# A change to a kernel

A Trainium2 kernel in raw Bass. Each change is traced through the code before it is run; then its result is given, and at the end why.

## The inputs

From the reference program:

~~~python
D_MODEL = 1024
BATCH = 1
SEQ = 256
DEPTH = 2
GRID_W = 64
CTX_LEN = 256
N_EVEN = (DEPTH + 1) // 2
N_ODD = DEPTH // 2
EPS = 1e-6
ROPE_HEAD_DIM = 64
ROPE_FREQS = ROPE_HEAD_DIM // 4
ROPE_BASE = 10000.0
SC_WIDTH = D_MODEL // 2
DA_HEADS = 4
DA_HEAD_DIM = ROPE_HEAD_DIM
DA_V_DIM = 2 * DA_HEAD_DIM
DA_QK_WIDTH = DA_HEADS * 2 * DA_HEAD_DIM
DA_WIDTH = DA_HEADS * DA_V_DIM
Q_BLOCK = 128
EVEN_SPLITS = (SC_WIDTH, 2 * SC_WIDTH, 3 * SC_WIDTH, 3 * SC_WIDTH + DA_QK_WIDTH, 3 * SC_WIDTH + 2 * DA_QK_WIDTH)
EVEN_IN = 3 * SC_WIDTH + 2 * DA_QK_WIDTH + DA_WIDTH
EVEN_OUT = SC_WIDTH + DA_WIDTH
POOL_WINDOWS = (2, 4, 8, 16)
POOL_RADII = tuple(w // 2 for w in POOL_WINDOWS)
POOL_GROUPS = 4
POOL_WIDTH = D_MODEL // 2
POOL_GROUP_DIM = POOL_WIDTH // POOL_GROUPS
RET_HEADS = 4
RET_QK_DIM = ROPE_HEAD_DIM
RET_V_DIM = 2 * RET_QK_DIM
RET_QK_WIDTH = RET_HEADS * RET_QK_DIM
RET_WIDTH = RET_HEADS * RET_V_DIM
RET_CHUNK = 128
ODD_OUT = POOL_WIDTH + RET_WIDTH
TOP_K = 4
def setup_inputs(seed=0):
    out = dict(first_inputs(seed))
    for name, value in second_inputs(seed + 1).items():
        if name != "x":
            out[name + "_2"] = value
    return out
def setup_inputs(seed=0):
    import zlib
    import numpy as np
    out = dict(_drawn_inputs(seed))
    spreads = {}
    factors = {'da_q_norm': 5.52,
     'da_k_norm': 4.811,
     'da_lq1': 7.666,
     'da_lk1': 8.0,
     'da_lq2': 6.449,
     'da_lk2': 8.0,
     'da_subln_g': 2.728,
     'pool_scale': 3.641,
     'ret_gn_g': 6.269,
     'ffn_conv_b': 8.0,
     'g_post_mix_2': 2.937,
     'attn_norm_w_2': 2.945,
     'hgrn_lb_2': 3.703,
     'hgrn_norm_w_2': 6.402,
     'g_post_ffn_2': 4.393,
     'b_router_2': 4.231,
     'b_gu_2': 8.0,
     'b_down_2': 8.0}
    for name, (base, spread) in spreads.items():
        noise = np.random.default_rng([zlib.crc32(name.encode()), seed]).standard_normal(out[name].shape)
        drawn = base * np.exp(spread * noise) if base else spread * noise
        out[name] = __import__('jax').numpy.asarray(drawn.astype(out[name].dtype))
    for name, factor in factors.items():
        out[name] = (out[name] * factor).astype(out[name].dtype)
    return out
~~~

## The kernel

This version passes the check below. Parts that the changes do not touch are left out, as marked.

~~~python
from contextlib import ExitStack
import numpy as np
import concourse.bass as bass
from concourse import mybir
ALU = mybir.AluOpType
ACT = mybir.ActivationFunctionType
AX = mybir.AxisListType
F32 = mybir.dt.float32
I32 = mybir.dt.int32
P = 128
D = 1024
DC = D // P
S = 256
T2 = 512
FFN = 2816
FC = FFN // P
EPS = 1e-6
LAM0 = 0.2
NE = 32
# ... lines 20 to 25 stand in the diff
VEC = [("cin", 16), ("c2", 8), ("mod_b0", 48), ("mod_b1", 48), ("mod_b2", 48),
       ("n1_0", 8), ("n2_0", 8), ("n1_1", 8), ("n2_1", 8), ("scw", 12), ("qg", 1), ("kg", 1),
       ("lq1", 1), ("lk1", 1), ("lq2", 1), ("lk2", 1), ("subln", 1),
       ("pscale", 4), ("decf", 4), ("decb", 4), ("gng", 1),
       ("fcw_0", 66), ("fcw_1", 66), ("fcb_0", 22), ("fcb_1", 22),
       ("gpm", 8), ("gqm", 8), ("anw", 4), ("hlb", 8), ("hnw", 4), ("gpf", 8), ("gqf", 8),
# ... lines 32 to 36 left out
def offsets(spec):
    at, out = 0, {}
# ... lines 39 to 42 left out
VOFF, NV = offsets(VEC)
TOFF, NT = offsets(TAB)
# ... lines 45 to 80 left out
def program(nc, xin, vec, tab, late, brouter, mod_w, ev_w_in, ev_w_out, od_w_in, od_w_out, pool_w,
            ffn_w_up, ffn_w_down, w_ada, w_in2, w_out2, w_router, w_gu, w_down, out):
    with ExitStack() as ctx:
        def sb(name, shape, dt=F32):
            return ctx.enter_context(nc.sbuf_tensor(name, shape, dt))
        def sem(name):
            return ctx.enter_context(nc.semaphore(name))
        wring = sb("wring", [P, RING, SLOT])
        xT = sb("xT", [P, DC, T2])
        hT = sb("hT", [P, DC, T2])
        big = sb("big", [P, 24, T2])
        tmp = sb("tmp", [P, 6, T2])
# ... lines 93 to 103 left out
        bank = [ctx.enter_context(nc.psum_tensor(f"bank{i}", [P, 512], F32)) for i in range(8)]
        def V(name, a=0, b=None):
            at, n = VOFF[name]
            return vecs[:, at + a:at + (n if b is None else b)]
        def V1(name, i=0):
            return V(name, i, i + 1)
        def C(name, a=0, b=None):
            at, n = TOFF[name]
# ... lines 112 to 127 left out
        bank_free = [sem(f"bank_free{i}") for i in range(8)]
        w_full = [sem(f"w_full{i}") for i in range(RING)]
        w_used = sem("w_used")
        names = {}
        def G(name):
            if name not in names:
                names[name] = sem(name)
            return names[name]
        turn = {}
# ... lines 137 to 142 stand in the diff
            return bank[b]
        def freed(eng, key):
            b, n = turn[key]
            eng.wait_ge(bank_free[b], n + 1)
        def release(ins, key):
            ins.then_inc(bank_free[turn[key][0]], 1)
        block = ctx.enter_context(nc.Block())
        def colsrc(w, c0, n=256, k0=0, k1=8):
            return (w[128 * k0:128 * k1, c0:c0 + n].rearrange("(k p) n -> p k n", p=P), (k1 - k0) * n)
        UNITS = [(h, qt) for h in range(4) for qt in range(4)]
        A2 = [(0, (0, 2, 4, 6)), (0, (1, 3, 5, 7)), (1, (0, 2)), (1, (1, 3)), (1, (4, 6)), (1, (5, 7))]
        NORM = [(0, 0, T2), (0, 3, T2), (1, 0, T2), (1, 3, S), (2, 0, S), (2, 3, S)]
# ... lines 155 to 213 left out
        gate = big[:, 13, 64:128].rearrange("p (t e) -> p t e", t=2)
# ... lines 215 to 218 left out
        cum = big[:, 13, 384:416]
        rt = big[:, 13, 416:512]
        le = big[:, 14, 0:NE]
        le2 = big[:, 14, NE:2 * NE]
        col = big[:, 14, 2 * NE:2 * NE + 3]
# ... lines 224 to 229 stand in the diff
                for j in range(2)}
        IN_NORM = {1: (1, 5), 2: (2, 0), 3: (2, 3), 4: (2, 4)}
        MOD_ORDER = [(m, part) for m in range(3) for part in range(6)]
        @block.tensor
        def _(pe):
            pending = [0]
            def mm(o, l, r, start, stop, inc=None):
                ins = pe.matmul(o, l, r, start=start, stop=stop, skip_group_check=True)
                if inc is not None:
                    ins.then_inc(inc, 1)
                elif pending[0]:
                    ins.then_inc(w_used, 1)
                    pending[0] -= 1
                return ins
            def claim(key, b=None):
                if b is None:
                    b = ringbank[0] % 4
                    ringbank[0] += 1
                turn[key] = (b, turns[b])
                if turns[b]:
                    pe.wait_ge(bank_free[b], turns[b])
# ... lines 251 to 260 stand in the diff
                bk, fl = claim(key)
                for i, s in enumerate(srcs):
                    waits(i)
                    last = i == len(srcs) - 1
                    mm(bk[:, 0:s.shape[-1]], mat, s, i == 0, last, fl if last else None)
            def norm(n):
                T = NORM[n][2]
                stat(("stat", n), ones, [hT[:, c, 0:T] for c in range(DC)],
                     lambda c: pe.wait_ge(G("x_squared"), DC * n + c + 1))
                if n in IN_NORM:
                    modulation(*IN_NORM[n])
            seen = [0]
            def hwait(n, c):
                if DC * n + c + 1 > seen[0]:
                    seen[0] = DC * n + c + 1
                    pe.wait_ge(G("h_ready"), seen[0])
            def modulation(m, part):
                w = (mod_w[0], mod_w[1], w_ada[0])[m].rearrange("(p t) n -> p t n", t=8)
                bk, fl = claim(("mr", m, part), 7)
                for s in range(4):
                    ws = slot((w[:, 2 * s:2 * s + 2, D * part:D * part + D], 2048)).rearrange("p (k n) -> p k n", k=2)
                    for k in range(2):
                        t = 2 * s + k
                        for g in range(4):
                            mm(bk[32 * g:32 * g + 32, 0:256], cs[:, t, :], ws[:, k, 256 * g:256 * g + 256],
                               t == 0, t == 7, fl if t == 7 and g == 3 else None)
                    done()
            def turn_rows(m, part):
                freed(pe, ("mr", m, part))
                bk, fl = claim(("mod", m, part), 6 if m == 0 else 7)
                for i in range(2):
                    ins = pe.transpose(bk[:, P * i:P * i + P], rows[:, part % 2, P * i:P * i + P], ident)
                ins.then_inc(fl, 1)
            def project(keys, src, n, T, wait=True, first=0, tok0=0):
                ws = slot(src).rearrange("p (k n) -> p k n", k=8)
                for cc, key in enumerate(keys):
                    bk, fl = claim(key)
                    for k in range(DC):
                        if wait:
                            hwait(n, k)
                        mm(bk[:, 0:T], ws[:, k, P * cc:P * cc + P], hT[:, k, tok0:tok0 + T],
                           k == 0, k == DC - 1, fl if k == DC - 1 else None)
                done()
            def project_rows(tag, w, c0, n, tiles, cols=range(2)):
                for s in cols:
                    ws = slot(colsrc(w, c0 + 256 * s)).rearrange("p (k n) -> p k n", k=8)
                    for tt in tiles:
                        bk, fl = claim((tag, s, tt))
                        for k in range(DC):
                            hwait(n, k)
# ... lines 311 to 317 stand in the diff
                    for g in range(ng):
                        k0, k1 = 8 * g, min(8 * g + 8, len(srcs))
                        ws = slot(colsrc(w, 256 * pair, 256, k0, k1)).rearrange("p (k n) -> p k n", n=256)
                        for cc in range(2):
                            for k in range(k0, k1):
                                if pair == 0 and cc == 0:
                                    waits(k)
# ... lines 325 to 330 stand in the diff
                norm(n)
                for jj in range(FC // 2):
                    project([("fa", l, 2 * jj + i) for i in range(2)], colsrc(ffn_w_up[l], 256 * jj), n, T)
                    project([("fb", l, 2 * jj + i) for i in range(2)], colsrc(ffn_w_up[l], FFN + 256 * jj), n, T)
                    if jj == 0:
# ... lines 336 to 341 stand in the diff
            modulation(0, 0)
            turn_rows(0, 0)
            modulation(0, 1)
            turn_rows(0, 1)
            bk, fl = claim("lam")
            pe.wait_ge(G("lam_prod"), 1)
            mm(bk[:, 0:2], ones[0:64, :], sm[0:64, 0:2], True, True, fl)
# ... lines 349 to 394 left out
            def fill(u, held):
                ws = held.rearrange("p (k n) -> p k n", k=8)
# ... lines 397 to 407 left out
            for u in range(len(UNITS) + 2):
                if u < len(UNITS):
                    scores(u)
                    if u == 0:
                        held = slot(colsrc(win, 2560 + 256))
                    elif u >= 4 and u % 2 == 0:
                        part, j = FILL[u]
                        held = slot(colsrc(win, 512 * part + P * j))
                    fill(u, held)
                    if u == 3 or (u >= 4 and u % 2):
                        done()
                if u in MOD_U:
                    modulation(1, MOD_U.index(u))
                if u - 1 in MOD_U:
                    turn_rows(1, MOD_U.index(u - 1))
                if 1 <= u <= len(UNITS):
                    turn_p(u - 1)
                if u >= 2:
# ... lines 426 to 434 stand in the diff
            turn_rows(*IN_NORM[2])
            project([("rq", 0), ("rq", 1)], colsrc(win, 512), 2, S)
            project_rows("v1", win, 1024, 2, range(4))
            for i in range(4):
                key = ("rk", i) if i < 2 else ("rq", i - 2)
                freed(pe, key)
                bk, fl = claim(("rrot", i))
                mm(bk[:, 0:S], rotm, RK[i][:, 0:S] if i < 2 else RQ[i - 2], True, True, fl)
# ... lines 443 to 476 left out
            ws = slot((pool_w[0].rearrange("g c d -> c g d"), 512))
# ... lines 478 to 515 left out
            def a_pv(pair):
# ... lines 517 to 520 left out
                for i in range(len(hs)):
                    for kt in range(qt + 1):
                        for u, (bk, fl) in zip(pair, bks):
                            h = A2[u][1][i]
                            q0 = 64 * (h % 2)
                            at = P * (i * (qt + 1) + kt)
                            last = i == len(hs) - 1 and kt == qt
# ... lines 528 to 590 left out
            contract("wo2", w_out2[0], CAT2, S, lambda k: pe.wait_ge(G("cat2"), k + 1))
# ... lines 592 to 605 left out
            for k in range(DC):
                s = k % 4
                hwait(5, k)
# ... lines 609 to 634 left out
            mm(bk[:, 0:2 * (MAXB + 1)], ones, diag, True, True, fl)
            pe.wait_ge(G("gates"), 1)
            bk, fl = claim("gt")
            for tt in range(2):
                mm(bk[0:NE, P * tt:P * tt + P], gate[:, tt, :], ident, tt == 0, tt == 1, fl if tt else None)
            freed(pe, ("bd", 1))
            freed(pe, "gt")
            for i in range(4):
                bk, fl = claim(("acc", i), i)
                for c in (2 * i, 2 * i + 1):
# ... lines 645 to 654 stand in the diff
                    ins.then_inc(inc, 1)
            def halves(bk, i):
                return bk[CAP * i:CAP * i + CAP, :]
            def kchunk(x, k):
                at = P * (k % 4) + CAP * (k // 4)
                return x[:, at:at + CAP]
            def gather(sels, inc):
                pe.wait_ge(G("m_sel"), sels)
                for tt in range(2):
                    for i in range(2):
                        last = tt == 1 and i == 1
                        xmm(halves(bank[7], i), SEL[:, tt, :], H2[:, tt, T2 * i:T2 * i + T2], tt == 0, tt == 1,
                            G("m_rows") if last else inc if (tt == 0 and i == 0) else None)
# ... lines 668 to 671 left out
            def bias():
# ... lines 673 to 675 left out
            def gate_up(ts, e, first=None):
                for t in ts:
                    ws = wslot(t, e)
# ... lines 679 to 687 left out
            def down(e):
                for s in range(4):
                    ws = wslot(GUC + s, e).rearrange("p (j n) -> p j n", j=2)
                    for j in range(2):
                        k = 2 * s + j
                        for i in range(2):
                            last = j == 1 and i == 1
# ... lines 695 to 703 left out
            for b in range(4, 8):
                pe.wait_ge(bank_free[b], turns[b])
# ... lines 706 to 756 left out
        def _(act):
            chain = [0]
            def link(ins):
                chain[0] += 1
                ins.then_inc(G("act_chain"), 1)
                act.wait_ge(G("act_chain"), chain[0])
            def A(o, i, f, **kw):
                return act.activation(o, i, f, **kw)
# ... lines 765 to 772 left out
            def norm_root(n, ready):
                m, part, T = NORM[n]
                if n in (0, 2, 4):
                    logs()
                for c in range(DC):
                    ready(c)
                    A(hT[:, c, 0:T], xT[:, c, 0:T], ACT.Square).then_inc(G("x_squared"), 1)
                rstd(("stat", n), tmp[:, 0, 0:T], D, T).then_inc(G("rstd"), 1)
            def norm_affine(n):
                m, part, T = NORM[n]
                act.wait_ge(G("gsc"), n + 1)
                for c in range(DC):
                    act.wait_ge(G("x_scaled"), DC * n + c + 1)
                    for hf in range(T // S):
                        ins = A(hT[:, c, S * hf:S * hf + S], hT[:, c, S * hf:S * hf + S], ACT.Identity,
                                scale=gsc[:, n, c, hf:hf + 1], bias=modv[:, m, 8 * part + c, hf:hf + 1])
                    ins.then_inc(G("h_ready"), 1)
                if n in IN_NORM:
                    take_rows(*IN_NORM[n])
            def norm(n, ready):
                norm_root(n, ready)
                norm_affine(n)
            def ffn(l, T):
                for j in range(FC):
                    bk = full(act, ("fa", l, j))
                    if j >= 4:
                        freed(act, ("fb", l, j - 4))
                    A(tmp[:, j % 4, 0:T], bk[:, 0:T], ACT.Identity, scale=V1(f"fcw_{l}", FC + j),
                      bias=V1(f"fcb_{l}", j)).then_inc(G("ffn_mid"), 1)
                    if j % 2:
# ... lines 803 to 808 stand in the diff
                if i >= 2:
                    full(act, ("mod", *MOD_ORDER[i - 2]))
                release(A(rows[:, part % 2, :], bk[:, 0:256], ACT.Copy), ("mr", m, part))
            act.dma_start(vecs[:, :], vec).then_inc(G("vecs_in"), 16)
            act.dma_start(tabs[:, :], tab).then_inc(G("tabs_in"), 16)
            act.wait_ge(G("vecs_in"), 16)
            act.wait_ge(G("cs_zero"), 1)
            A(cs[:, :, 0:2], V("cin").rearrange("p (t w) -> p t w", w=2), ACT.Silu)
            A(cs[:, :, 2], V("c2"), ACT.Silu).then_inc(G("cond"), 1)
# ... lines 818 to 827 left out
            def qk_rstd(c):
                if c >= 2:
                    act.wait_ge(G("qk_norm"), c - 1)
                rstd(("qks", c), tmp[:, 2 + c % 2, :], 64, T2).then_inc(G("qk_rstd"), 1)
# ... lines 832 to 846 left out
            def exps(u):
# ... lines 848 to 852 left out
                for m in range(2):
                    bk = full(act, ("s", u, m))
                    release(A(tmp[:, 2 * (u % 2) + m, 0:w], bk[:, 0:w], ACT.Exp, scale=0.125,
                              bias=sm[:, 8 + 8 * (u % 2) + m:9 + 8 * (u % 2) + m],
# ... lines 857 to 882 left out
                if u >= 2:
                    copy_o(u - 2)
            freed(act, ("o", len(UNITS) - 1))
            full(act, ("g", 0, 3))
            for h in range(4):
                A(hT[:, h, :], Oh(h), ACT.Square).then_inc(G("o_squared"), 1)
# ... lines 889 to 895 stand in the diff
            link(A(sm[:, 24:32], sm[:, 24:32], ACT.Copy, scale=-1.0))
            def decay(h):
                if h:
                    act.wait_ge(G("rd_done"), h)
                else:
                    act.wait_ge(G("dist"), 1)
                A(RD[h], DISTF, ACT.Exp, scale=sm[:, 24 + h:25 + h])
                A(EXPB, DISTB, ACT.Exp, scale=sm[:, 28 + h:29 + h]).then_inc(G("decays"), 1)
            decay(0)
            for i in range(2):
                bk = full(act, ("rk", i))
                release(A(RK[i], bk[:, :], ACT.Copy), ("rk", i))
# ... lines 908 to 956 left out
            for h in range(4):
# ... lines 958 to 961 left out
                A(CAT2[4 + h], CAT2[4 + h], ACT.Exp, scale=-1.0).then_inc(G("exp_b"), 1)
# ... lines 963 to 967 left out
            def a_exp(u):
# ... lines 969 to 972 left out
                for i in range(len(hs)):
                    ins = A(tmp[:, u % 4, w * i:w * i + w], tmp[:, u % 4, w * i:w * i + w], ACT.Exp,
                            bias=st[:, i:i + 1], accum_out=st[:, 4 + i:5 + i])
# ... lines 976 to 1043 left out
            norm(5, lambda c: act.wait_ge(G("x_mixed"), c + 1))
# ... lines 1045 to 1051 left out
            for tt in range(2):
                act.wait_ge(G("neg_top"), tt + 1)
                A(rt[:, 32 * tt:32 * tt + 32], lg[:, tt, :], ACT.Exp, bias=sm[:, 104 + tt:105 + tt]).then_inc(G("gate_exp"), 1)
# ... lines 1055 to 1057 left out
            def take_rows_x(n):
                act.wait_ge(G("m_rows"), n)
                A(XS, bank[7][:, :], ACT.Copy).then_inc(G("m_rows_out"), 1)
            def sig(n):
                act.wait_ge(G("m_glu_in"), n)
                A(SI, GL, ACT.Sigmoid, scale=1.702).then_inc(G("m_sig"), 1)
            def take_act(n):
                act.wait_ge(G("m_at"), n)
                A(AC, bank[6][:, :], ACT.Copy).then_inc(G("m_ac"), 1)
            def take_g(n):
                act.wait_ge(G("m_gt"), n)
                A(SGT, bank[7][:, 0:S], ACT.Copy).then_inc(G("m_sgt"), 1)
# ... lines 1070 to 1083 left out
            for c in range(DC):
                A(hT[:, c, 0:S], bank[c // 2][:, S * (c % 2):S * (c % 2) + S], ACT.Square).then_inc(G("fin_sq"), 1)
            act.wait_ge(G("fin_stat"), 1)
            link(A(tmp[:, 0, 0:S], bank[4][:, 0:S], ACT.Ln, scale=1.0 / D, bias=C("eps")))
            A(tmp[:, 0, 0:S], tmp[:, 0, 0:S], ACT.Exp, scale=-0.5).then_inc(G("fin_rstd"), 1)
        @block.vector
        def _(dve):
            chain = [0]
            v = dve
            def link(ins):
                chain[0] += 1
                ins.then_inc(G("dve_chain"), 1)
                dve.wait_ge(G("dve_chain"), chain[0])
            def TT(o, a, b, op):
                return v.tensor_tensor(o, a, b, op)
            def TS(o, a, s1, s2, op0, op1=None):
                return v.tensor_scalar(o, a, s1, s2, op0, op1) if op1 is not None else v.tensor_scalar(o, a, s1, None, op0)
            def STT(o, a, s1, b, op0, op1):
                return v.scalar_tensor_tensor(o, a, s1, b, op0, op1)
            MUL, ADD, SUB = ALU.mult, ALU.add, ALU.subtract
            def modulation(m, part):
                w = 2 if m < 2 else 1
                key = ("mod", m, part)
                bk = full(dve, key)
                mv = modv[:, m, 8 * part:8 * part + 8, :].rearrange("p (g i) w -> p g i w", i=2)
                bs = V(f"mod_b{m}", 8 * part, 8 * part + 8).rearrange("p (g i) -> p g i", i=2)
                tr = bk[:, 0:256].rearrange("p (i g w) -> p g i w", i=2, g=4)
                for x in range(w):
                    ins = TT(mv[:, :, :, x], tr[:, :, :, 2 if m == 2 else x], bs, ADD)
                release(ins, key)
                if part % 3 == 1:
                    freed(dve, key)
                    gain = (("n1_0", "n2_0"), ("n1_1", "n2_1"), ("gpm", "gpf"))[m][part // 3]
                    STT(gsc[:, 2 * m + part // 3, :, 0:w], modv[:, m, 8 * part:8 * part + 8, 0:w], 1.0,
                        V(gain).unsqueeze(2).to_broadcast([P, DC, w]), ADD, MUL).then_inc(G("gsc"), 1)
            def norm(n):
                T = NORM[n][2]
                dve.wait_ge(G("rstd"), n + 1)
                for c in range(DC):
                    TT(hT[:, c, 0:T], xT[:, c, 0:T], tmp[:, 0, 0:T], MUL).then_inc(G("x_scaled"), 1)
            def residual(tag, m, part, T):
                for c in range(DC):
                    bk = full(dve, (tag, c))
                    for hf in range(T // S):
                        ins = STT(xT[:, c, S * hf:S * hf + S], bk[:, S * hf:S * hf + S],
                                  modv[:, m, 8 * part + c, hf:hf + 1], xT[:, c, S * hf:S * hf + S], MUL, ADD)
                    release(ins, (tag, c))
            def seg(ap, T):
                return ap[:, 0:T].rearrange("p (g s) -> p g s", s=S)
            def ffn(l, T):
                for j in range(FC):
                    t = seg(tmp[:, j % 4, :], T)
                    bk = seg(full(dve, ("fa", l, j)), T)
                    dve.wait_ge(G("ffn_mid"), FC * l + j + 1)
                    link(STT(t[:, :, 1:S], bk[:, :, 0:S - 1], V1(f"fcw_{l}", j), t[:, :, 1:S], MUL, ADD))
                    release(STT(t[:, :, 0:S - 1], bk[:, :, 1:S], V1(f"fcw_{l}", 2 * FC + j), t[:, :, 0:S - 1],
                                MUL, ADD), ("fa", l, j))
                    if j % 2:
                        for i in (j - 1, j):
                            bk = full(dve, ("fb", l, i))
                            dve.wait_ge(G("ffn_silu"), FC * l + i + 1)
                            release(TT(big[:, i, 0:T], tmp[:, i % 4, 0:T], bk[:, 0:T], MUL), ("fb", l, i))
# ... lines 1146 to 1151 stand in the diff
            TT(sm[0:64, 1:2], V("lq2")[0:64], V("lk2")[0:64], MUL).then_inc(G("lam_prod"), 1)
            TT(sm[:, 32:36], V("hlb", 0, 4), V("hlb", 4, 8), SUB).then_inc(G("lb_diff"), 1)
            dve.wait_ge(G("tabs_in"), 16)
            norm(0)
            modulation(0, 0)
            modulation(0, 1)
            freed(dve, "lam")
            TS(sm[:, 4:5], sm[:, 2:3], sm[:, 3:4], LAM0, SUB, ADD).then_inc(G("lam"), 1)
            def qk_norm(c):
                dve.wait_ge(G("qk_rstd"), c + 1)
                STT(big[:, c, :], big[:, c, :], V("qg") if c < 4 else V("kg"), tmp[:, 2 + c % 2, :],
                    MUL, MUL).then_inc(G("qk_norm"), 1)
            def turn_pairs(x, t, key):
# ... lines 1165 to 1185 left out
            def att_p(u):
# ... lines 1187 to 1194 left out
                STT(e0, e0, sm[:, o + 4:o + 5], e1, MUL, SUB).then_inc(G("att_p"), 1)
            def conv_gates(part, j):
                cx, y = big[:, 20 + j, :], Yc(j)
                if part == 2:
# ... lines 1199 to 1203 left out
                    yy, cc = seg(y, T2), seg(cx, T2)
# ... lines 1205 to 1210 left out
            for u in range(len(UNITS) + 1):
# ... lines 1212 to 1217 left out
                if u - 1 in MOD_U:
                    modulation(1, MOD_U.index(u - 1))
            for h in range(4):
                dve.wait_ge(G("o_rstd"), h + 1)
                link(STT(Oh(h), Oh(h), V("subln"), tmp[:, h, :], MUL, MUL))
# ... lines 1223 to 1229 stand in the diff
                s_ = slice(S * kt, S * kt + S)
                TS(DISTF[:, s_], C("rbase"), -128.0 * kt, 0.0, ADD, ALU.max)
                TS(MASKF[:, s_], C("rbase"), -128.0 * kt, 0.0, ADD, ALU.is_ge)
                TS(MASKB[:, s_], C("rbase"), -128.0 * kt, 0.0, ADD, ALU.is_le)
                link(TS(DISTB[:, s_], C("rbase"), -1.0, 128.0 * kt, MUL, ADD))
                TS(DISTB[:, s_], DISTB[:, s_], 0.0, None, ALU.max)
                c_ = slice(T2 + S * kt, T2 + S * kt + S)
                TS(DISTF[:, c_], C("rbase"), 256.0 - 128.0 * kt, None, ADD)
                ins = TS(DISTB[:, c_], C("rbase"), -1.0, 256.0 + 128.0 * kt, MUL, ADD)
            ins.then_inc(G("dist"), 1)
            modulation(*IN_NORM[2])
            for h in range(4):
# ... lines 1242 to 1244 left out
                TT(RD[h], RD[h], EXPB, ADD).then_inc(G("rd_done"), 1)
# ... lines 1246 to 1259 left out
            for g, r in enumerate((1, 2, 4, 8)):
# ... lines 1261 to 1267 left out
                TT(RCAT[g], w_, RCAT[g], SUB).then_inc(G("pooled"), 1)
            for h in range(4):
                dve.wait_ge(G("ro_rstd"), h + 1)
                link(STT(RO[h], RO[h], V("gng"), RS[h], MUL, MUL))
                TT(RCAT[4 + h], RO[h], RG[h], MUL).then_inc(G("ro_normed"), 1)
# ... lines 1273 to 1279 left out
            TS(sm[:, 36:40], sm[:, 32:36], -1.0, 1.0, MUL, ADD).then_inc(G("lb_rest"), 1)
            norm(4)
            dve.wait_ge(G("lb_rest"), 1)
            for h in range(4):
                freed(dve, ("frg", h))
                TS(KD[h], KE[h], sm[:, 36 + h:37 + h], sm[:, 32 + h:33 + h], MUL, ADD).then_inc(G("forget"), 1)
# ... lines 1286 to 1290 left out
            for h in range(4):
# ... lines 1292 to 1294 left out
                TT(KD[h].rearrange("p (n c) -> p n c", c=HC), b3[:, :, HC - 1:HC].to_broadcast([P, S // HC, HC]), b3,
                   SUB).then_inc(G("scanned"), 1)
# ... lines 1297 to 1316 left out
            def a_p(u):
# ... lines 1318 to 1323 left out
                TT(t, t, st[:, 0:n].unsqueeze(2).to_broadcast([P, n, w]), MUL).then_inc(G("a_p"), 1)
# ... lines 1325 to 1366 left out
            TT(pgain, V("gqm"), modv[:, 2, 16:24, 0], MUL).then_inc(G("pgain"), 1)
# ... lines 1368 to 1371 left out
            for h in range(4):
# ... lines 1373 to 1375 left out
                TT(CAT2[4 + h], OR[h], GR[h], MUL).then_inc(G("cat2"), 1)
            dve.wait_ge(G("post_rstd"), 1)
            for c in range(DC):
                link(TT(Y2[c], Y2[c], tmp[:, 0, 0:S], MUL))
                TT(xT[:, c, 0:S], xT[:, c, 0:S], Y2[c], ADD).then_inc(G("x_mixed"), 1)
# ... lines 1381 to 1428 left out
            for tt in range(2):
                dve.wait_ge(G("gate_exp"), tt + 1)
                link(v.tensor_tensor_reduce(out=gate[:, tt, :], in0=rt[:, 32 * tt:32 * tt + 32], in1=msk[:, tt, :],
                                            scale=1.0, scalar=0.0, op0=MUL, op1=ADD,
# ... lines 1433 to 1458 left out
            def take_x(n):
                dve.wait_ge(G("m_x"), n)
                v.tensor_copy(XG, bank[7][:, :]).then_inc(G("m_xg"), 1)
            def activate(n):
                dve.wait_ge(G("m_glu"), n)
                TS(GL, bank[4][:, :], 7.0, None, ALU.min).then_inc(G("m_glu_in"), 1)
                dve.wait_ge(G("m_lin"), n)
                TS(LI, bank[5][:, :], 7.0, -7.0, ALU.min, ALU.max).then_inc(G("m_lin_in"), 1)
                dve.wait_ge(G("m_glu_in"), n)
                dve.wait_ge(G("m_lin_in"), n)
                STT(LI, LI, 1.0, GL, ADD, MUL).then_inc(G("m_prod"), 1)
                dve.wait_ge(G("m_prod"), n)
                dve.wait_ge(G("m_sig"), n)
                TT(AV, LI, SI, MUL).then_inc(G("m_act"), 1)
            def take_y(n):
                dve.wait_ge(G("m_y"), n)
                v.tensor_copy(YK, bank[6][:, :]).then_inc(G("m_yk"), 1)
# ... lines 1476 to 1496 left out
            TT(fgain, V("gqf"), modv[:, 2, 40:48, 0], MUL)
# ... lines 1498 to 1502 left out
            for c in range(DC):
                link(STT(YF[c], bank[c // 2][:, S * (c % 2):S * (c % 2) + S], fgain[:, c:c + 1], tmp[:, 0, 0:S], MUL, MUL))
                TT(xT[:, c, 0:S], xT[:, c, 0:S], YF[c], ADD).then_inc(G("x_final"), 1)
        @block.sync
        def _(sp):
# ... lines 1508 to 1526 stand in the diff
                c = sp.value_load(itab[0:1, 1, bass.ds(e - 1, 1)], min_val=0, max_val=MAXB - 2)
                for s in range(RING):
                    sp.wait_ge(G("moe_used"), c * RING + (s + 1))
                    src = (w_gu[0, bass.ds(e, 1), P * s:P * s + P, :].rearrange("a p n -> p (a n)") if s < GUC else
                           w_down[0, bass.ds(e, 1), 256 * (s - GUC):256 * (s - GUC) + 256, :].rearrange(
                               "a (j p) n -> p j (a n)", p=P))
                    load(n0 + s, src, SLOT)
            for c in range(DC):
                sp.wait_ge(G("x_final"), c + 1)
                sp.dma_start(out[P * c:P * c + P, :], xT[:, c, 0:S]).then_inc(G("stored"), 16)
            sp.wait_ge(G("stored"), 16 * DC)
def columns(a):
    return np.asarray(a).reshape(-1, P).T
def kernel(**inputs):
# ... lines 1541 to 1564 left out
    tab, late = tables()
# ... lines 1566 to 1573 left out
    args = [nc.dram_tensor("in_" + n, a.shape, mybir.dt.from_np(a.dtype), kind="ExternalInput").ap()
            for n, a in arrays.items()]
    args.append(nc.dram_tensor("out_x", (D, S), F32, kind="ExternalOutput").ap())
# ... lines 1577 to 1579 left out
~~~

## The check

Each version is built for the chip and then run in the instruction-level simulator with its race detector on. The run must end, and the outputs must be finite and agree with the reference within bounds. A version can fail by a data race, a semaphore race, a deadlock, NaN or inf, wrong values, a read of memory that it has not written, or a refusal by the build. The simulator fills memory that was never written with NaN and refuses most reads of bytes that still belong to an earlier tile. The race detector takes semaphore waits and drains, with what follows from them, as order. Queue order serves between TensorE's matmuls and transposes, except in the row-tile case below; on another engine it does not order a compute instruction's write after an earlier compute instruction's read, whatever the distance. It also counts as data races, when nothing orders them, two engines on one PSUM bank and 32-partition quadrant, reads included; two matmuls from different row tiles of one tiling mode into one bank and quadrant; and two Pool instructions in which different Q7 cores both read or both write the same 16 partitions, the cores being counted from each operand's start partition. A wait on an engine's compute instruction covers its earlier compute instructions. Most reads of SBUF or PSUM bytes last written under another tensor's name are refused, padding included.

## Change 1, to the kernel above

~~~diff
--- before.py
+++ after.py
@@ -20,6 +20,7 @@
 CAP = 64
 MAXB = S * 4 // CAP + NE
 RING = 12
+NARROW = 7
 SLOT = 2048
 GUC = 8
 HC = 32
@@ -137,6 +138,15 @@
         turns = [0] * 8
         ringbank = [0]
         stream = []
+        places = []
+        ring_now = [RING]
+        ring_use = [[0, -1] for _ in range(RING)]
+        def place():
+            i = min(range(ring_now[0]), key=lambda i: ring_use[i][1])
+            uses, last = ring_use[i]
+            ring_use[i] = [uses + 1, len(places)]
+            places.append((i, uses, last))
+            return i, uses
         def full(eng, key):
             b, n = turn[key]
             eng.wait_ge(bank_full[b], n + 1)
@@ -224,6 +234,23 @@
         diag = big[:, 15, 0:2 * (MAXB + 1)]
         LP = GL[:, 0:S]
         pgain = sm[:, 112:120]
+        NPAIR = FC
+        HSUM = [wring[:, NARROW + i // 2, 1024 * (i % 2):1024 * (i % 2) + 1024].rearrange("p (k s) -> p k s", k=4)
+                for i in range(4)]
+        WSUM = [wring[:, NARROW + 2 + i, :].rearrange("p (t k n) -> p t k n", t=4, k=4) for i in range(2)]
+        PART = [[wring[:, NARROW + 4, 768 * i + S * x:768 * i + S * x + S] for x in range(3)] for i in range(2)]
+        COUT = [tmp[:, 4:6, :], big[:, 22:24, :]]
+        PRODUCTS = {}
+        order = 0
+        for i in range(NPAIR + 1):
+            for name in ("first", "b22", "t2", "t1", "b21", "t3", "t4"):
+                who = i - 1 if name == "b22" else i
+                if 0 <= who < NPAIR:
+                    order += 1
+                    PRODUCTS[who, name] = order
+        def pair_banks(i):
+            return [bank[4 * (i % 2) + x][:, 0:S] for x in range(4)]
+        PAIR_SLOT = {}
         MOE = {}
         MOD_U = (3, 5, 9, 13, 15)
         FILL = {4 + 6 * pr + 2 * i + j: (part, 2 * pr + j) for pr in range(2) for i, part in enumerate((1, 2, 0))
@@ -251,10 +278,10 @@
                 turns[b] += 1
                 return bank[b], bank_full[b]
             def slot(src):
-                n = len(stream)
                 stream.append(src)
-                pe.wait_ge(w_full[n % RING], 16 * (n // RING + 1))
-                return wring[:, n % RING, :]
+                i, uses = place()
+                pe.wait_ge(w_full[i], 16 * (uses + 1))
+                return wring[:, i, :]
             def done():
                 pending[0] += 1
             def stat(key, mat, srcs, waits):
@@ -311,7 +338,7 @@
                             mm(bk[:, 0:256], hT[:, k, P * tt:P * tt + P], ws[:, k, :],
                                k == 0, k == DC - 1, fl if k == DC - 1 else None)
                     done()
-            def contract(tag, w, srcs, T, waits):
+            def contract(tag, w, srcs, T, waits, behind=None):
                 ng = (len(srcs) + 7) // 8
                 for pair in range(4):
                     b2 = [claim((tag, 2 * pair + cc)) for cc in range(2)]
@@ -325,6 +352,8 @@
                                 last = k == len(srcs) - 1
                                 mm(b2[cc][0][:, 0:T], ws[:, k - k0, P * cc:P * cc + P], srcs[k],
                                    k == 0, last, b2[cc][1] if last else None)
+                                if behind and pair == 0 and cc == 0 and k == 3:
+                                    behind()
                         done()
             def ffn(l, T):
                 n = 1 + 2 * l
@@ -336,6 +365,64 @@
                         turn_rows(*IN_NORM[n])
                 contract(("dn", l), ffn_w_down[l], [big[:, j, 0:T] for j in range(FC)], T,
                          lambda j: freed(pe, ("fb", l, j)))
+            def ffn_seven():
+                norm(1)
+                for b in range(8):
+                    if turns[b]:
+                        pe.wait_ge(bank_free[b], turns[b])
+                own = {}
+                def product(i, name, o, mats, movs, start=False):
+                    for k in range(4):
+                        mm(o, mats[k], movs[k], start and k == 0, k == 3, G("st_prod") if k == 3 else None)
+                def weights(ws, kh, nh):
+                    return [ws[:, 4 * kh + k, P * nh:P * nh + P] for k in range(4)]
+                def sums(i, t):
+                    return [WSUM[i % 2][:, t, k, :] for k in range(4)]
+                def moving(kh, th):
+                    return [hT[:, 4 * kh + k, S * th:S * th + S] for k in range(4)]
+                def hsum(x):
+                    return [HSUM[x][:, k, :] for k in range(4)]
+                def late():
+                    last_product(NPAIR - 1)
+                def last_product(i):
+                    pe.wait_ge(G("st_c22"), i + 1)
+                    product(i, "b22", pair_banks(i)[2], weights(own[i], 1, 1), hsum(3))
+                    done()
+                for i in range(NPAIR):
+                    x0, x1, y0, y1 = pair_banks(i)
+                    PAIR_SLOT[i] = len(stream)
+                    own[i] = slot(colsrc(ffn_w_up[0], FFN * (i % 2) + 256 * (i // 2))).rearrange("p (k n) -> p k n", k=8)
+                    if i >= 2:
+                        pe.wait_ge(G("st_out"), i - 1)
+                        pe.wait_ge(G("st_c11"), i - 1)
+                    if i == 0:
+                        for k in range(4):
+                            hwait(1, k)
+                    product(i, "first", x0, weights(own[i], 0, 0), moving(0, 0), True)
+                    if i:
+                        last_product(i - 1)
+                    if i == 0:
+                        for k in range(4, 8):
+                            hwait(1, k)
+                        pe.wait_ge(G("st_hsum"), 1)
+                    pe.wait_ge(G("st_wsum"), i + 1)
+                    product(i, "t2", x1, sums(i, 1), hsum(1), True)
+                    product(i, "t1", y0, sums(i, 0), hsum(0), True)
+                    pe.wait_ge(G("st_p1"), i + 1)
+                    product(i, "b21", x0, weights(own[i], 1, 0), moving(1, 0))
+                    pe.wait_ge(G("st_u2"), i + 1)
+                    if i == 0:
+                        pe.wait_ge(G("st_hsum"), 3)
+                    product(i, "t3", x1, sums(i, 2), hsum(2))
+                    product(i, "t4", y1, sums(i, 3), moving(1, 1), True)
+                ring_now[0] = RING
+                PAIR_SLOT["back"] = len(places) - 1
+                for i in range(NARROW, RING):
+                    ring_use[i][1] = PAIR_SLOT["back"]
+                pe.wait_ge(G("st_out"), NPAIR - 1)
+                pe.wait_ge(G("st_c11"), NPAIR - 1)
+                contract(("dn", 0), ffn_w_down[0], [big[:, j, :] for j in range(FC)], T2,
+                         lambda j: pe.wait_ge(G("st_act"), j + 1), late)
             pe.wait_ge(G("tabs_in"), 16)
             norm(0)
             pe.wait_ge(G("cond"), 1)
@@ -426,9 +513,12 @@
                     pv(u - 2)
             for h in range(4):
                 stat(("os", h), ones, [hT[:, h, :]], lambda i: pe.wait_ge(G("o_squared"), h + 1))
+            ring_now[0] = NARROW
+            PAIR_SLOT["free"] = max(ring_use[i][1] for i in range(NARROW, RING)) + 1
             contract("wo0", ev_w_out[0], [Yc(j) for j in range(4)] + [Oh(h) for h in range(4)], T2,
                      lambda k: freed(pe, ("g", 0, k)) if k < 4 else pe.wait_ge(G("o_normed"), k - 3))
-            ffn(0, T2)
+            ffn_seven()
+            turn_rows(*IN_NORM[1])
             norm(2)
             win = od_w_in[0]
             project([("rk", 0), ("rk", 1)], colsrc(win, 768), 2, T2)
@@ -645,10 +735,12 @@
                     mm(bk[:, S * (c % 2):S * (c % 2) + S], BD[:, P * c:P * c + P], GT, c % 2 == 0, True)
             base = len(stream)
             MOE["slot0"] = base
+            for s in range(RING):
+                place()
             def wslot(s, e):
-                n = base + s
-                pe.wait_ge(w_full[n % RING], e * 16 + 16 * (n // RING + 1))
-                return wring[:, n % RING, :]
+                i, uses, last = places[base + s]
+                pe.wait_ge(w_full[i], e * 16 + 16 * (uses + 1))
+                return wring[:, i, :]
             def xmm(o, l, r, start, stop, inc=None):
                 ins = pe.matmul(o, l, r, start=start, stop=stop, skip_group_check=True)
                 if inc is not None:
@@ -803,6 +895,35 @@
                         for i in (j - 1, j):
                             freed(act, ("fa", l, i))
                             A(tmp[:, i % 4, 0:T], tmp[:, i % 4, 0:T], ACT.Silu).then_inc(G("ffn_silu"), 1)
+            def ffn_seven():
+                for i in range(NPAIR + 1):
+                    if i < NPAIR:
+                        act.wait_ge(G("st_prod"), PRODUCTS[i, "first"])
+                        if i >= 2:
+                            act.wait_ge(G("st_c22"), i - 1)
+                        A(PART[i % 2][0], pair_banks(i)[0], ACT.Copy).then_inc(G("st_p1"), 1)
+                    jj = (i - 1) // 2
+                    if i % 2:
+                        act.wait_ge(G("st_out"), i)
+                        act.wait_ge(G("st_c11"), i)
+                        for c in range(2):
+                            j = 2 * jj + c
+                            if j >= 4:
+                                act.wait_ge(G("st_act"), j - 3)
+                            A(tmp[:, j % 4, :], COUT[0][:, c, :], ACT.Identity, scale=V1("fcw_0", FC + j),
+                              bias=V1("fcb_0", j)).then_inc(G("ffn_mid"), 1)
+                    if i < NPAIR:
+                        act.wait_ge(G("st_prod"), PRODUCTS[i, "b21"])
+                        if i >= 2:
+                            if i % 2:
+                                act.wait_ge(G("st_act"), 2 * jj)
+                            else:
+                                act.wait_ge(G("st_conv"), i // 2)
+                        A(COUT[i % 2][:, 0, 0:S], pair_banks(i)[0], ACT.Copy).then_inc(G("st_c11"), 1)
+                    if i % 2:
+                        act.wait_ge(G("st_conv"), jj + 1)
+                        for j in (2 * jj, 2 * jj + 1):
+                            A(tmp[:, j % 4, :], tmp[:, j % 4, :], ACT.Silu).then_inc(G("ffn_silu"), 1)
             def take_rows(m, part):
                 bk = full(act, ("mr", m, part))
                 i = MOD_ORDER.index((m, part))
@@ -889,7 +1010,7 @@
             for h in range(4):
                 rstd(("os", h), tmp[:, h, :], P, T2).then_inc(G("o_rstd"), 1)
             norm(1, lambda c: freed(act, ("wo0", c)))
-            ffn(0, T2)
+            ffn_seven()
             norm(2, lambda c: freed(act, (("dn", 0), c)))
             act.dma_start(xT[:, 2:DC, S:T2], late.rearrange("p (k s) -> p k s", s=S)).then_inc(G("late_loaded"), 16)
             link(A(sm[:, 24:32], vecs[:, VOFF["decf"][0]:VOFF["decf"][0] + 8], ACT.Exp))
@@ -1146,6 +1267,77 @@
                     if j == 1:
                         modulation(*IN_NORM[1 + 2 * l])
                 residual(("dn", l), l, 5, T)
+            def ffn_seven():
+                def weight_sums(i):
+                    at, uses, last = places[PAIR_SLOT[i]]
+                    ws = wring[:, at, :].rearrange("p (k n) -> p k n", k=8)
+                    b11, b12, b21, b22 = ws[:, 0:4, 0:P], ws[:, 0:4, P:], ws[:, 4:8, 0:P], ws[:, 4:8, P:]
+                    t1, t2, t3, t4 = (WSUM[i % 2][:, t] for t in range(4))
+                    dve.wait_ge(w_full[at], 16 * (uses + 1))
+                    if i >= 2:
+                        dve.wait_ge(G("st_prod"), PRODUCTS[i - 2, "t4"])
+                    link(TT(t1, b12, b11, SUB))
+                    link(TT(t2, b22, t1, SUB))
+                    TT(t3, b22, b12, SUB)
+                    TT(t4, t2, b21, SUB).then_inc(G("st_wsum"), 1)
+                def hidden_sums():
+                    for k in range(4):
+                        dve.wait_ge(G("h_ready"), DC + 5 + k)
+                        link(TT(HSUM[0][:, k, :], hT[:, k, S:T2], hT[:, 4 + k, S:T2], ADD))
+                        ins = TT(HSUM[1][:, k, :], HSUM[0][:, k, :], hT[:, k, 0:S], SUB)
+                    ins.then_inc(G("st_hsum"), 1)
+                    TT(HSUM[2], hT[:, 0:4, 0:S], hT[:, 0:4, S:T2], SUB).then_inc(G("st_hsum"), 1)
+                    dve.wait_ge(G("st_hsum"), 1)
+                    TT(HSUM[3], hT[:, 4:8, 0:S], HSUM[1], SUB).then_inc(G("st_hsum"), 1)
+                def u2(i):
+                    p1, q2, q3 = PART[i % 2]
+                    dve.wait_ge(G("st_p1"), i + 1)
+                    dve.wait_ge(G("st_prod"), PRODUCTS[i, "t2"])
+                    TT(q2, pair_banks(i)[1], p1, ADD).then_inc(G("st_u2"), 1)
+                def lower(i):
+                    x0, x1, y0, y1 = pair_banks(i)
+                    p1, q2, q3 = PART[i % 2]
+                    dve.wait_ge(G("st_prod"), PRODUCTS[i, "t3"])
+                    link(TT(q3, x1, p1, ADD))
+                    TT(COUT[i % 2][:, 1, S:T2], y0, q3, ADD).then_inc(G("st_c22"), 1)
+                    dve.wait_ge(G("st_prod"), PRODUCTS[i, "t4"])
+                    TT(COUT[i % 2][:, 0, S:T2], q3, y1, SUB)
+                def upper(i):
+                    dve.wait_ge(G("st_prod"), PRODUCTS[i, "b22"])
+                    TT(COUT[i % 2][:, 1, 0:S], pair_banks(i)[2], PART[i % 2][1], ADD).then_inc(G("st_out"), 1)
+                def convolve(jj):
+                    for c in range(2):
+                        j = 2 * jj + c
+                        t, co = seg(tmp[:, j % 4, :], T2), seg(COUT[0][:, c, :], T2)
+                        dve.wait_ge(G("ffn_mid"), j + 1)
+                        link(STT(t[:, :, 1:S], co[:, :, 0:S - 1], V1("fcw_0", j), t[:, :, 1:S], MUL, ADD))
+                        ins = STT(t[:, :, 0:S - 1], co[:, :, 1:S], V1("fcw_0", 2 * FC + j), t[:, :, 0:S - 1], MUL, ADD)
+                    ins.then_inc(G("st_conv"), 1)
+                def gate(jj):
+                    dve.wait_ge(G("st_out"), 2 * jj + 2)
+                    dve.wait_ge(G("st_c11"), 2 * jj + 2)
+                    for c in range(2):
+                        j = 2 * jj + c
+                        dve.wait_ge(G("ffn_silu"), j + 1)
+                        TT(big[:, j, :], tmp[:, j % 4, :], COUT[1][:, c, :], MUL).then_inc(G("st_act"), 1)
+                dve.wait_ge(w_used, PAIR_SLOT["free"])
+                weight_sums(0)
+                hidden_sums()
+                for i in range(NPAIR):
+                    if i + 1 < NPAIR:
+                        weight_sums(i + 1)
+                    if i:
+                        upper(i - 1)
+                        if i % 2 == 0:
+                            gate(i // 2 - 1)
+                    u2(i)
+                    if i % 2:
+                        convolve(i // 2)
+                    lower(i)
+                upper(NPAIR - 1)
+                gate(NPAIR // 2 - 1)
+                residual(("dn", 0), 0, 5, T2)
+                modulation(*IN_NORM[1])
             v.memset(cs[:, :, :], 0.0).then_inc(G("cs_zero"), 1)
             dve.wait_ge(G("vecs_in"), 16)
             TT(sm[0:64, 0:1], V("lq1")[0:64], V("lk1")[0:64], MUL)
@@ -1223,7 +1415,7 @@
                 TS(Oh(h), Oh(h), 1.0 - LAM0, None, MUL).then_inc(G("o_normed"), 1)
             residual("wo0", 0, 2, T2)
             norm(1)
-            ffn(0, T2)
+            ffn_seven()
             norm(2)
             dve.wait_ge(G("x_scaled"), 3 * DC)
             for kt in range(2):
@@ -1508,19 +1700,26 @@
             sp.dma_start(xT[:, :, :], xin).then_inc(G("x_loaded"), 16)
             n0 = MOE["slot0"]
             def load(n, src, w):
-                sp.dma_start(wring[:, n % RING, 0:w] if len(src.shape) == 2 else
-                             wring[:, n % RING, 0:w].rearrange("p (k n) -> p k n", k=src.shape[1]),
-                             src).then_inc(w_full[n % RING], 16)
+                i = places[n][0]
+                sp.dma_start(wring[:, i, 0:w] if len(src.shape) == 2 else
+                             wring[:, i, 0:w].rearrange("p (k n) -> p k n", k=src.shape[1]),
+                             src).then_inc(w_full[i], 16)
+            def wait_free(n):
+                i, uses, last = places[n]
+                if last >= 0:
+                    sp.wait_ge(w_used, min(last + 1, n))
+                if last == PAIR_SLOT["back"]:
+                    sp.wait_ge(G("st_prod"), PRODUCTS[NPAIR - 1, "b22"])
+                    sp.wait_ge(G("st_out"), NPAIR)
             for n, (src, w) in enumerate(stream):
-                if n >= RING:
-                    sp.wait_ge(w_used, n - RING + 1)
+                wait_free(n)
                 load(n, src, w)
             def expert(s, e):
                 if s < GUC:
                     return w_gu[0, e, P * s:P * s + P, :]
                 return w_down[0, e, 256 * (s - GUC):256 * (s - GUC) + 256, :].rearrange("(j p) n -> p j n", p=P)
             for s in range(RING):
-                sp.wait_ge(w_used, n0 + s - RING + 1)
+                wait_free(n0 + s)
                 load(n0 + s, expert(s, 0), SLOT)
             sp.wait_ge(G("tables"), 1)
             with sp.Fori(1, NE) as e:
~~~

### Trace

1. Hunks in order.
   - `NARROW = 7`.
   - `place()` replaces `n % RING` by a least-recently-used slot pick.
   - New views: HSUM (wring slots 7, 8), WSUM (9, 10), PART (11), COUT (`tmp[:, 4:6]`, `big[:, 22:24]`). New table PRODUCTS.
   - `slot` uses `place`. `contract` gains `behind`.
   - PE `ffn_seven`: seven products per 256-column weight block, on banks 0-3 or 4-7, with st_* semaphores.
   - The ring is narrowed before "wo0". `turn_rows(1,5)` moves behind the FFN.
   - `wslot` reads `places`.
   - ACT and DVE get their own `ffn_seven`. SP gets `wait_free`.

2. Algebra. With A[th][kh]=h and B[kh][nh]=weights, T1=b12-b11, T2=b22-T1, T3=b22-b12, T4=T2-b21. HSUM gives S1=A21+A22, S2=S1-A11, S3=A11-A21, S4=A12-S2.
   - Banks: x0=A11·B11, then +A12·B21 = C11. x1=S2·T2, then +S3·T3. y0=S1·T1, then +S4·B22. y1=A22·T4.
   - `q2`=P1+P6, `q3`=P1+P6+P7, C22=y0+q3, C21=q3-y1, C12=(y0+S4·B22)+q2. This is Winograd's form, signs right.
   - Destinations agree: `COUT[..][:, 1, 0:S]` is column half 1, token half 0 (C12), and `[:, 0, S:T2]` is C21.

3. PSUM flags. "first", "t2", "t1", "t4" start their banks; "b21", "t3", "b22" add. The Trainium skill's PSUM page says a start clears bits over the whole bank; each of the four groups has its own bank, so none clears another. The partial reads come before each add: "b21" waits `st_p1`, "t3" waits `st_u2`, "b22" waits `st_c22`.

4. PRODUCTS numbering. i=0: first 1, t2 2, t1 3, b21 4, t3 5, t4 6. i=1: first 7, b22(0) 8, t2 9. PE issues first, `last_product(i-1)`, t2, t1, b21, t3, t4: the same order. b22(21) is number 154, issued from `late`. The counts match.

5. Bank reuse. Pair i waits `st_out` and `st_c11` at i-1, meaning upper(i-2) and C11(i-2). On DVE, upper(i-2) follows lower(i-2), so x1, y0 and y1 reads are covered; the ACT PART read precedes C11.
   - Before pair 0, PE waits `bank_free[b]` for all claimed turns. The last bank 7 claim, ("mr",1,5), is released by `take_rows` in ACT's `norm_affine(1)`, before ACT's `ffn_seven`, so no cycle.
   - Contract ("dn",0) uses banks 0-3 (pair 20) after `st_out`≥21 and `st_c11`≥21. Pair 21 holds banks 4-7.
   - Could `turn_rows(1,5)` hit bank 7 while lower(21) reads y1? It follows the contract, whose k=21 waits `st_act`≥22; gate(10) comes after lower(21) and upper(21). Closed.

6. PART and WSUM reuse.
   - PART p1 at i≥2 waits `st_c22`≥i-1, after the linked q3 read of p1.
   - q2 is rewritten by u2(i+2) after upper(i) read it; the link in lower(i+1) lies between.
   - q3 has the same kind of link between.
   - WSUM[i%2] waits t4(i-2), its last reader.
   - In weight_sums, T1 and T2 are linked before their readers; T3 reads only the weights.
   - HSUM: each `link` orders S1 before S2, `st_hsum`≥1 precedes S4, and PE waits 1 before t2 and 3 before t3. `h_ready` DC+5+k is channel 4+k of norm 1.

7. COUT.
   - ACT C11(2) into COUT[0] waits `st_conv`≥1; convolve(0) waited `ffn_mid`, so ACT's own Identity read is ordered too.
   - C11(3) into COUT[1] waits `st_act`≥2, both reads of gate(0).
   - DVE lower(2) follows convolve(0) with a link in weight_sums(3) between. lower(21) follows gate(9) with the link in lower(20) between.
   - convolve reads DVE's own writes: it waits `ffn_mid`, behind ACT's `st_out`≥i. gate waits `st_out` and `st_c11` at 2jj+2.
   - `tmp[j % 4]` at j=4 waits `st_act`≥1, after the gate read of j=0.

8. Progress across engines, trips 0 to 2.
   - DVE 0: sums(0), hidden, sums(1), u2(0), lower(0). ACT 0: p1, C11.
   - DVE 1: sums(2), upper(0) (needs b22(0), issued by PE after first(1)), u2(1), convolve(0). ACT 1: p1(1) comes before its `st_out` wait, so u2(1) is served; then Identity, C11(1), and Silu after `st_conv`.
   - DVE 2: sums(3), upper(1), gate(0). b22(1) needs first(2), which needs `st_out`≥1 and `st_c11`≥1, both met. gate(0) needs Silu of j=0, 1, behind convolve(0) already run.
   - Last trips: ACT 21 does jj=10; ACT 22 is empty. DVE's upper(21) needs `late`.

9. `late` and the ring. In contract pair 0, cc 0, k=3, b22(21) is issued after one load and `st_act`≥4. After widening, the lowest `last` values are pairs 15 to 20, so the first six dn loads wait only for older pairs. The seventh and later have `last`=back and wait w_used≥back+1, b22(21) and `st_out`≥22. PE reaches `late` on the first load alone; the k=4 matmul then carries the pending w_used. Is there a cycle? None: gate(10) follows upper(21), and k=4 onwards waits `st_act` in order.
   - These waits also cover slots 7-11: HSUM's last reader is b22(21), WSUM's is t4(21), and PART's is upper(21).

10. Narrowing. DVE waits w_used≥`PAIR_SLOT["free"]`, one past the last use of slots 7-11, before writing them; later places choose 0-6. Done order equals place order: done(i-1) comes after slot(i) is claimed but before done(i). DVE's read of a weight slot is ordered before its reload through `st_wsum` → PE t2 → w_used. `PAIR_SLOT[i] = len(stream)` equals the place index because `slot` appends to both lists. The per-slot w_full target is 16·(uses+1).

11. MoE slots. Twelve `place()` calls choose twelve distinct slots. The dn contract takes 3·4=12 slots, so every slot's `last` has moved past "back". `wslot`, `wait_free` and the loads use the same tuples, and the largest w_used target is still the stream length.

12. Modulation (1,5). `take_rows` fills rows[1]; the transpose now follows the contract and DVE's modulation follows residual dn in the same order. norm(2) uses gsc 3 and shift (1,0), older. The next ("mr",2,0) claim on bank 7 waits for its release. `ffn_mid` and `ffn_silu` still advance 22, which `FC * l` expects.

13. Space and legality. No new tensor is added: HSUM fills two slots, WSUM two, PART 1536 of 2048 columns. Each vector op has at most one PSUM input. About ten semaphores are added; the full count cannot be formed, since lines are left out. The aliases of Yc, Oh and `tmp` 4-5 stand in left-out lines; by PE's wo0 matmuls and the h_ready chain, printed readers are ordered before COUT writes.

14. Weighing. No fault follows from the printed lines. The riskiest access is the reload of slots 7-11, closed by `sp.wait_ge(G("st_out"), NPAIR)` with the b22 wait; next is bank 7 in `turn_rows`, closed by `st_act`. The remainder is semaphore supply, rounding of the fp32 Winograd sums and left-out aliases. The forecast is a pass.

Verdict before the run: it passes the check (chance of passing: 82 in 100).

### Result

The version passed the check. It also gave the right result on a Trainium2 chip.

## Why change 1 passed

A near version failed with a data race:

~~~text
PsumBankConflict: PSUM bank conflict (core 0): PE WRITE(bank0) and the earlier Activation READ(bank0) both use PSUM bank 0, partitions 0-31, and nothing orders them: the earlier instruction is Activation instruction #192 and engine PE is only synchronized with Activation instructions through #190.
Prior Instruction I-4994 : ACT Activation wait:S[st_prod]>=1 out=[dt.float32@wring_set+22528:[[24576, 128], [1, 256]]] in=[dt.float32@bank0_set:[[512, 128], [1, 256]], 0, 1, 0] func=ActivationFunctionType.Copy  update:S[st_p1]++1
[cut]
~~~

From that version to this one (the hunks that bear on the fault; 6 others are left out):

~~~diff
--- before.py
+++ after.py
@@ -250,6 +250,5 @@
                     PRODUCTS[who, name] = order
         def pair_banks(i):
-            a, b = bank[2 * (i % 3)], bank[2 * (i % 3) + 1]
-            return a[:, 0:S], a[:, S:T2], b[:, 0:S], b[:, S:T2]
+            return [bank[4 * (i % 2) + x][:, 0:S] for x in range(4)]
         PAIR_SLOT = {}
         MOE = {}
@@ -406,5 +407,5 @@
                         pe.wait_ge(G("st_hsum"), 1)
                     pe.wait_ge(G("st_wsum"), i + 1)
-                    product(i, "t2", x1, sums(i, 1), hsum(1))
+                    product(i, "t2", x1, sums(i, 1), hsum(1), True)
                     product(i, "t1", y0, sums(i, 0), hsum(0), True)
                     pe.wait_ge(G("st_p1"), i + 1)
~~~

The easiest place to break is the overlap at the start of each pair. ACT copies P1 out of x0 (`A(PART[i % 2][0], pair_banks(i)[0], ACT.Copy)`) while PE goes straight on to "t2" and "t1"; PE waits on `st_p1` only before "b21". Nothing orders "t2" behind that copy, so x1 must not share x0's bank.

`return [bank[4 * (i % 2) + x][:, 0:S] for x in range(4)]` gives each of the four targets its own bank. For pair 0 the copy reads bank 0, while "t2" writes bank 1 and "t1" bank 2.

The near version had `a[:, 0:S], a[:, S:T2]`: x0 and x1 were halves of one bank, and "t2" ran without its own start. Its message names the ACT read of bank0 with `wait:S[st_prod]>=1` and `update:S[st_p1]++1`, which is pair 0's P1 copy. The PE write is likely "t2" of pair 0: "t1" went to the other bank, and "b21" waits for `st_p1`.

The rule is in the check's text, the message and the Trainium skill's PSUM page: a TensorE write and a ScalarE read of one bank and quadrant collide even on disjoint columns. PE's later additions into x0, x1 and y0 wait for `st_p1`, `st_u2` and `st_c22`.

The trace in hindsight. The forecast was right. Step 3 comes nearest to the deciding point: "each of the four groups has its own bank". It uses that only for start flags, orders the additions by their waits, and never asks whether "t2" may write while ACT still copies P1. Step 14 instead ranks the reload of slots 7-11 and bank 7 first, so the risk that the near version shows was met without being named.

Recounted: 22 pairs of seven products end at 154, the six first dn loads wait for pairs 15 to 20, and ten semaphores are new. The pass settles, for the tested inputs, the rounding and semaphore-supply doubts of steps 13 and 14. The aliases of `Yc` and `Oh` rested on left-out lines.

To carry over. When matmuls for several partial results are interleaved with copies on another engine, check for each copy which matmul PE can issue before the next wait on it, and that this matmul's target is in another PSUM bank or 32-partition quadrant, not merely other columns.
